# A change to a kernel

A Trainium2 kernel in raw Bass. Each change is traced through the code before it is run; then its result is given, and at the end why.

## The inputs

From the reference program:

~~~python
D_MODEL = 1024
BATCH = 1
SEQ = 512
DEPTH = 2
DEC_BATCH = 1
DEC_SEQ = 64
PAST_LEN = 128
CHUNK = 64
Q_BLOCK = 128
DSA_Q_BLOCK = 32
NORM_EPS = 1e-6
SUBLN_EPS = 1e-5
N_EVEN = (DEPTH + 1) // 2
N_ODD = DEPTH // 2
MLA_HEADS = 8
MLA_NOPE = 128
MLA_ROPE = 64
MLA_V = 128
Q_LORA = 384
KV_LORA = 256
ROPE_THETA = 10000.0
MLA_SCALE = (MLA_NOPE + MLA_ROPE) ** -0.5
DIFF_HEADS = 8
DIFF_DIM = 64
DIFF_SCALE = DIFF_DIM ** -0.5
DIFF_QK = DIFF_HEADS * 2 * DIFF_DIM
DSA_HEADS = 8
DSA_DIM = 128
DSA_W = DSA_HEADS * DSA_DIM
DSA_SCALE = DSA_DIM ** -0.5
IDX_HEADS = 8
IDX_DIM = 64
IDX_SCALE = IDX_DIM ** -0.5 * IDX_HEADS ** -0.5
DSA_TOPK = 256
NUM_BUCKETS = 32
MAX_DISTANCE = 128
REL_HEADS = 8
D_FF = -(-8 * D_MODEL // (3 * 256)) * 256
IN_EVEN = Q_LORA + KV_LORA + MLA_ROPE + 3 * DIFF_QK
SPLIT_EVEN = [Q_LORA, Q_LORA + KV_LORA, Q_LORA + KV_LORA + MLA_ROPE,
              Q_LORA + KV_LORA + MLA_ROPE + DIFF_QK, Q_LORA + KV_LORA + MLA_ROPE + 2 * DIFF_QK]
~~~

The reference program's inputs, by name, type and shape:

~~~text
x_prompt: float32 [1, 512, 1024]
x_sample: float32 [1, 64, 1024]
cache_mla_ckv: float32 [1, 1, 128, 256]
cache_mla_kpe: float32 [1, 1, 128, 64]
cache_diff_k: float32 [1, 1, 128, 8, 128]
cache_diff_v: float32 [1, 1, 128, 8, 128]
cache_dsa_k: float32 [1, 1, 128, 8, 128]
cache_dsa_v: float32 [1, 1, 128, 8, 128]
cache_dsa_kidx: float32 [1, 1, 128, 64]
g_attn_even: float32 [1, 1024]
w_in_even: float32 [1, 1024, 3776]
g_q_lora: float32 [1, 384]
w_q_up: float32 [1, 384, 1536]
g_kv_lora: float32 [1, 256]
w_kv_up: float32 [1, 256, 2048]
lambda_q1: float32 [1, 64]
lambda_k1: float32 [1, 64]
lambda_q2: float32 [1, 64]
lambda_k2: float32 [1, 64]
g_diff_subln: float32 [1, 128]
w_out_even: float32 [1, 2048, 1024]
g_attn_odd: float32 [1, 1024]
w_in_odd: float32 [1, 1024, 3656]
w_out_odd: float32 [1, 1024, 1024]
rel_bias_table: float32 [32, 8]
g_ffn: float32 [2, 1024]
w_gate: float32 [2, 1024, 2816]
w_up: float32 [2, 1024, 2816]
w_down: float32 [2, 2816, 1024]
g_final: float32 [1024]
~~~

## The kernel

This version passes the check below. Parts that the changes do not touch are left out, as marked.

~~~python
import math
from contextlib import ExitStack
import numpy as np
import concourse.bass as bass
from concourse import mybir
F32 = mybir.dt.float32
F32R = mybir.dt.float32r
BF16 = mybir.dt.bfloat16
ALU = mybir.AluOpType
ACT = mybir.ActivationFunctionType
P = 128
D = 1024
DT = D // P
SEQ, DEC, PAST = 512, 64, 128
CHUNK = 64
NT = SEQ + DEC
HALF = NT // 2
NK = NT + PAST
KHALF = NK // 2
QT = SEQ // P
TOK_TILES = QT + 1
NORM_EPS, SUBLN_EPS = 1e-6, 1e-5
HEADS = 8
HD = 128
Q_LORA, KV_LORA, ROPE = 384, 256, 64
QLT, KLT = Q_LORA // P, KV_LORA // P
MLA_SCALE = (HD + ROPE) ** -0.5
DIFF_DIM = 64
DIFF_SCALE = DIFF_DIM ** -0.5
DSA_SCALE = HD ** -0.5
IDX_DIM = 64
# ... lines 32 to 52 left out
    def add(self, *name):
        self.index[name] = len(self.names)
        self.names.append(name)
    def at(self, *name):
        return self.index[name]
    def made(self, *name):
        return self.index[name] + 1
def kind_of(h):
    return ("mla", "diff", "dsa")[h // HEADS]
# ... lines 62 to 88 left out
def build(nc, a, outs, scratch):
    units, acc, tr, sc, jobs = Order(), Order(), Order(), Order(), Order()
# ... lines 91 to 94 left out
    s_bank, s_prev = {}, {}
# ... lines 96 to 107 left out
    def scores(name, bank, last={}):
        sc.add(*name)
        s_bank[name] = bank
        s_prev[name] = last.get(bank)
        last[bank] = sc.made(*name)
    BIAS_AFTER = {i + 1: (2 * i, 2 * i + 1) for i in range(HEADS // 2)}
    def plan_prologue(g):
        if kind_of(g) == "mla":
# ... lines 116 to 122 stand in the diff
            for w in "qkv":
                unit(w, g, end=(w, g))
        for w in "qkv":
            group(w, g)
        jobs.add("q", g)
        jobs.add("k", g)
# ... lines 129 to 136 left out
    def plan_attention(h):
# ... lines 138 to 142 left out
        for s in range(SLOTS):
# ... lines 144 to 163 left out
            if c:
                what, k0, k1, total = c
                if k0 == 0 and what not in ("v", "ps") or (k0 == 0 and what == "v" and kind_of(g) != "mla"):
# ... lines 167 to 172 left out
                    else:
                        unit("pe", g, cols=2 * QLT * P, end=("ps", g), in_slot=True)
                if k1 == total:
                    group(what, g, use=LONG)
                    if kind_of(g) != "mla":
                        finished.append((what, g))
                    elif what in ("q", "v", "ps"):
# ... lines 180 to 187 stand in the diff
                    unit("wo", pair_out, m // 4, end=("wo", pair_out, m + 3), in_slot=True)
                if m % 4 == 3:
                    finished.append(("wo", pair_out, m // 4))
                group("wo", pair_out, m, use=SHORT)
            begins.append((("slot", h, s), len(units.names) - 1, set(used_up)))
# ... lines 193 to 204 left out
        for part, n in enumerate(PARTS):
# ... lines 206 to 224 left out
        unit(w, end=(w,))
# ... lines 226 to 255 left out
        for hh in range(HEADS):
# ... lines 257 to 300 left out
    with ctx:
        base = (nc.sbuf_base + 63) // 64 * 64
        cursor = [base]
# ... lines 304 to 308 left out
        def sb(name, shape, dt=F32):
            off = cursor[0]
            cursor[0] += size(shape, dt)
            return at(name, shape, dt, off)
        def overlay(start, *specs):
            out = []
            for name, shape, dt in specs:
                out.append(at(name, shape, dt, start))
                start += size(shape, dt)
            return out, start
# ... lines 319 to 329 left out
        sq_off = cursor[0]
        SQ, SACC = sb("SQ", [P, NT]), sb("SACC", [P, NT])
        IDN, ONES = sb("IDN", [P, P]), sb("ONES", [P, P])
        IDB = sb("IDB", [P, P], BF16)
        MROW, MONE = sb("MROW", [P, P], BF16), sb("MONE", [P, CHUNK], BF16)
# ... lines 335 to 350 left out
        BO = sb("BO", [P, 2, NT])
# ... lines 352 to 355 left out
        (COS, SIN), end = overlay(second, ("COS", [P, NT], F32), ("SIN", [P, NT], F32))
        assert end <= cursor[0]
        yq_off = cursor[0]
        YQ, YK, YV = sb("YQ", [P, NT]), sb("YK", [P, NK]), sb("YV", [P, NK])
        Qh = [sb(f"Qh{i}", [P, NT], F32R) for i in range(2)]
# ... lines 361 to 376 stand in the diff
            ("TOP8", [P, 2, 8], F32))
        assert end3 <= own
        (QIh, QIl), end3 = overlay(end3, ("QIh", [P, 4, NT], F32R), ("QIl", [P, 4, NT], F32R))
        (SCO,), e = overlay(mix_off, ("SCO", [P, 2 * P + 3 * P + 4 * P + DEC + PAST], F32))
        (XT,), e = overlay(arena, ("XT", [P, TOK_TILES, D], F32))
        nsk = max(e, arena + size([P, QLT + KLT, NT], F32) + size([P, HEADS // 2, NT], F32))
# ... lines 383 to 392 left out
        (KIF, KIC, KIh, KIl), e = overlay(
            arena, ("KIF", [P, TOK_TILES, IDX_DIM + HEADS], F32), ("KIC", [P, P], F32),
            ("KIh", [P, NK], F32R), ("KIl", [P, NK], F32R))
# ... lines 396 to 407 left out
        S = [pb("S0", 512), pb("S1", 512)]
        T = [pb("T0", 512), pb("T1", 512)]
        def sem(name):
            return ctx.enter_context(nc.semaphore(name))
        raw_in = [sem(f"raw_in{i}") for i in range(SLOTS_FFN)]
        w_hi, w_lo, w_lo_pool, w_used = sem("w_hi"), sem("w_lo"), sem("w_lo_pool"), sem("w_used")
        acc_done, acc_free = sem("acc_done"), sem("acc_free")
# ... lines 415 to 420 stand in the diff
        bias_in, kc_in, vc_in = [sem(f"bias_in{i}") for i in range(2)], sem("kc_in"), sem("vc_in")
        kf_out, vf_out, lat_out, kif_out, y_out = (sem(n) for n in ("kf_out", "vf_out", "lat_out", "kif_out", "y_out"))
        chain = sem("dve_chain")
        setup_c, setup_d = sem("setup_c"), sem("setup_d")
        xg_hi, xg_lo, sq_done, sacc = sem("xg_hi"), sem("xg_lo"), sem("sq_done"), sem("sacc")
        sum_done, sum_read, rt_done, rstd_done = (sem(n) for n in ("sum_done", "sum_read", "rt_done", "rstd_done"))
        lat_sq = sem("lat_sq")
        neg_max, exp_done, p_ready = sem("neg_max"), sem("exp_done"), sem("p_ready")
        pt_hi = sem("pt_hi")
        b_sq, rb_sqrt, o_norm, rope_sum = sem("b_sq"), sem("rb_sqrt"), sem("o_norm"), sem("rope_sum")
        sco_done, late_weighed, late_sco, sel_done = (sem(n) for n in ("sco_done", "late_weighed", "late_sco", "sel_done"))
        kidx_hi, kidx_lo = sem("kidx_hi"), sem("kidx_lo")
        sg_done, h_out, h_hi, h_lo = (sem(n) for n in ("sg_done", "h_out", "h_hi", "h_lo"))
        y_done, y_root, y_rstd = sem("y_done"), sem("y_root"), sem("y_rstd")
        y_taken = [sem(f"y_taken{c}") for c in range(2)]
        lam_dot, lam_exp, lat_ready, lat_root, rb_recip = (
            sem(n) for n in ("lam_dot", "lam_exp", "lat_ready", "lat_root", "rb_recip"))
# ... lines 438 to 444 left out
        def two(t, n=HALF):
# ... lines 446 to 448 left out
        def last_s(h):
            return sc.made("s", h, TOK_TILES - 1, 1 if kind_of(h) == "diff" else 0)
        def rows_of(t):
            return P if t < QT else DEC
        def keys_of(t):
            return P * (t + 1) if t < QT else DEC + PAST
        def q_cols(t):
            return slice(P * t, P * t + rows_of(t))
        def k_cols(t):
            return slice(0, keys_of(t)) if t < QT else slice(SEQ, NK)
        def step_of(h, t):
            return h * TOK_TILES + t
        def maps(h):
            return 2 if kind_of(h) == "diff" else 1
# ... lines 463 to 490 left out
        def _(sp):
# ... lines 492 to 494 left out
            def unit_loads(name):
# ... lines 496 to 509 left out
                hh = g % HEADS
# ... lines 511 to 526 left out
            def load_unit(*name):
# ... lines 528 to 530 left out
                if name[0] == "pe":
                    wq = a["w_q_up"][0]
                    half = ROPE // 2
                    for k in range(QLT):
                        rows = wq[k * P:(k + 1) * P, :].rearrange("p (h c) -> p h c", c=HD + ROPE)
# ... lines 536 to 643 left out
            for t in range(TOK_TILES):
# ... lines 645 to 647 left out
                sp.dma_start(dst, YT[0:rows_of(t), t, :]).then_inc(y_out, 16)
# ... lines 649 to 669 left out
        def job_of(name):
            w = name[0]
            if w == "qg":
                i = name[1]
                return YL[:, i, :], QGh[:, i, :], QGl[:, i, :]
            if w == "ckv":
# ... lines 676 to 688 stand in the diff
                n = NK if kind_of(g) == "mla" else NT
                return YK[:, 0:n], Kh[:, 0:n], Kl[:, 0:n]
            if w == "v":
                return VF[:, :, :], Vh[:, :, :], Vl[:, :, :]
            if w == "o":
                return BO[:, g % 2, :], MIXh[:, g % 2, :], MIXl[:, g % 2, :]
        def job_source(name):
            w = name[0]
            if w in ("qg", "ckv"):
                return lat_ready, jobs.made(*name)
            if w == "kpe":
                return lat_ready, jobs.made(*name)
# ... lines 701 to 708 stand in the diff
                return t_free, tr.made("v5", g)
            if w == "o":
                if kind_of(g) == "diff":
                    return o_norm, g - 7
                return acc_free, acc.made("pv", g)
        def job_room(name):
            w = name[0]
            if w == "qi":
                return s_done, last_s(15)
# ... lines 718 to 725 stand in the diff
                return (s_done, last_s(g - 1)) if g else None
            if w == "v":
                return (acc_done, acc.made("pv", g - 1)) if g else None
            if w == "o":
                before = g - g % 2 - 2
# ... lines 731 to 739 left out
        def _(pe):
# ... lines 741 to 747 left out
            def k_tile(out, wh, wl, col, m, xh, xl, first, last, width=HALF):
                lh, ll = wh[:, col:col + m], wl[:, col:col + m]
# ... lines 750 to 759 left out
            def norm_sum(i):
                if i:
                    pe.wait_ge(s_free, last_s(23 if i == 3 else 15))
# ... lines 763 to 776 left out
            def rotate_to_tokens(name):
                n = tr.at(*name)
                if n >= 2:
# ... lines 780 to 786 stand in the diff
                pe.wait_ge(x_in[2 * m // DT], 32)
                out = open_pair("x", m)
                for t in range(QT):
                    pe.transpose(out[:, t * P:(t + 1) * P], XT[:, t, m * P:(m + 1) * P], IDN[:, :])
                pe.transpose(out[:, SEQ:NT], XT[0:DEC, QT, m * P:(m + 1) * P], IDN[0:DEC, 0:DEC]).then_inc(acc_done, 1)
# ... lines 792 to 794 left out
            pe.matmul(out[0:HEADS, SEQ:REL], TAB[:, :], OH[:, SEQ:REL], start=True, stop=True).then_inc(acc_done, 1)
            for i in range(QLT + KLT):
# ... lines 797 to 799 left out
                for h in BIAS_AFTER.get(i, ()):
                    pe.wait_ge(v_ld, 16)
                    out = open_pair("bias", h)
                    pe.matmul(out[:, 0:SEQ], JREV[:, :], NSK[:, h, :], start=True, stop=True).then_inc(acc_done, 1)
# ... lines 804 to 841 left out
            def keys_to_tokens(g):
                out = rotate_to_tokens(("kc", g))
                pe.wait_ge(kc_in, 16 * (g - 7))
                pe.transpose(out[:, 0:P], KC[:, :], IDN[:, :]).then_inc(t_done, 1)
# ... lines 846 to 850 left out
            def values_to_tokens(h):
# ... lines 852 to 858 left out
                if kind_of(h) == "mla":
                    pe.transpose(out[:, P:2 * P], YV[:, NT:NK], IDN[:, :]).then_inc(t_done, 1)
                else:
                    pe.transpose(out[0:DEC, P:2 * P], YK[:, SEQ:NT], IDN[:, :]).then_inc(t_done, 1)
            def head_scores(h, t):
                kind, r, w = kind_of(h), rows_of(t), keys_of(t)
                qh, ql = Qh[h % 2], Ql[h % 2]
# ... lines 866 to 893 stand in the diff
                        if h == 16:
                            pe.wait_ge(sel_done, IDX_TILES.index(t) + 1)
                        if t < QT:
                            masks = [(slice(0, w), IDB[:, 0:r], SEL[:, first:first + n])]
                        else:
# ... lines 899 to 905 stand in the diff
                            for cols, mask_left, mask_right in masks:
                                pe.matmul(out[0:r, cols], mask_left, mask_right, start=False, stop=False)
                    ins.then_inc(s_done, 1)
# ... lines 909 to 919 left out
            def weighted_values(h):
                out = open_pair("pv", h)
                pe.wait_ge(t_free, tr.made("p", h, QT))
                pe.wait_ge(job_lo, jobs.made("v", h))
# ... lines 924 to 1008 left out
            def prologue(g):
                if kind_of(g) == "mla":
# ... lines 1011 to 1015 left out
                    pe.wait_ge(job_lo, jobs.made("ckv", KLT - 1))
                    pe.wait_ge(t_free, tr.made("cc"))
# ... lines 1018 to 1036 left out
            for t in range(TOK_TILES):
                out = rotate_to_tokens(("ki", t))
                r, n = rows_of(t), IDX_DIM + HEADS
                pe.transpose(out[0:r, 0:n], YK[0:n, t * P:t * P + r], IDN[0:n, 0:n]).then_inc(t_done, 1)
            pe.wait_ge(job_lo, jobs.made("qi", 3))
            pe.wait_ge(kidx_lo, 2)
# ... lines 1043 to 1060 stand in the diff
            def turn_result(t, c):
                n, r = tr.at("y", t, c), rows_of(t)
                if t:
                    pe.wait_ge(y_taken[c], t)
                else:
                    pe.wait_ge(t_free, n - 1)
# ... lines 1067 to 1084 left out
        def _(act):
            def unit_hi(name):
# ... lines 1087 to 1089 left out
                room = split_unit_room(name)
                if room:
                    act.wait_ge(*room)
                act.activation(WH[slot][:, 0:n], RAW[slot][:, 0:n], ACT.Copy).then_inc(w_hi, 1)
# ... lines 1094 to 1099 stand in the diff
                if name[0] == "v" and kind_of(name[1]) != "mla":
                    act.wait_ge(vc_in, 16 * (name[1] - 7))
                room = job_room(name)
                if room:
                    act.wait_ge(*room)
                act.activation(hi, src, ACT.Copy).then_inc(job_hi, 1)
            def x_tile(m, norm, gcol, x_made):
                act.wait_ge(*x_made)
                if norm < 4:
                    act.activation(XGh[:, m, :], X[:, m, :], ACT.Copy, scale=GV[:, gcol + m:gcol + m + 1]).then_inc(xg_hi, 1)
# ... lines 1110 to 1159 left out
            def exponents(h, t):
                kind, r, w = kind_of(h), rows_of(t), keys_of(t)
# ... lines 1162 to 1174 left out
            def turned_hi(h, t):
# ... lines 1176 to 1182 left out
                else:
                    act.activation(PSh[0:DEC, 0, :], out[0:DEC, 0:DEC], ACT.Copy)
                    act.activation(PSh[:, 1, :], out[:, DEC:2 * DEC], ACT.Copy).then_inc(pt_hi, 1)
            def b_square(h):
# ... lines 1187 to 1189 left out
                act.activation(SQ[:, :], BO[:, h % 2, :], ACT.Square).then_inc(b_sq, 1)
# ... lines 1191 to 1193 left out
            def attention(h):
                g, p = None if last_of_layer(h) else h + 1, finished_pair(h)
                for s in range(SLOTS):
# ... lines 1197 to 1206 left out
                    if s == 2:
                        job("v", h)
                    if s == 7 and g is not None and kind_of(g) != "mla":
                        cached_keys_hi(g)
                    begin("slot", h, s)
# ... lines 1212 to 1218 stand in the diff
                    job("o", p + 1)
            def tail(h, norm):
                if kind_of(h) == "diff":
# ... lines 1222 to 1230 left out
            def ffn(layer):
                norm = 2 * layer + 2
                root(2 * layer + 1)
                for part, n in enumerate(PARTS):
# ... lines 1235 to 1239 left out
                    with act.Fori(0, n // 2) as i:
                        for j in range(4):
# ... lines 1242 to 1245 left out
                            act.activation(WH[slot][:, :], RAW[slot][:, :], ACT.Copy).then_inc(w_hi, 1)
# ... lines 1247 to 1250 left out
                            else:
                                act.wait_ge(h_out, FREE + h0 + q + 1 + 2 * i)
                                act.activation(HHh[:, bass.ds(2 * i + q, 1), :], HF[:, q:q + 1, :], ACT.Copy).then_inc(h_hi, 1)
                    w0 = used_halves(layer, part)
                    def down(i, is_last=False):
                        for j in range(4):
# ... lines 1257 to 1259 left out
                            else:
# ... lines 1261 to 1267 left out
                                act.activation(WH[slot][:, 0:c], RAW[slot][:, 0:c], ACT.Copy).then_inc(w_hi, 1)
                            if part == 1 and j % 2:
# ... lines 1270 to 1273 left out
                                act.activation(SQ[:, :], tile, ACT.Square).then_inc(sq_done, 1)
                                if norm < 4:
                                    act.activation(XGh[:, bass.ds(m, 1), :].rearrange("p a n -> p (a n)"), tile, ACT.Copy,
# ... lines 1277 to 1283 stand in the diff
            job("k", 0)
            for h in LAYER_HEADS[0]:
                attention(h)
# ... lines 1287 to 1294 left out
            act.activation(KIh[0:IDX_DIM, 0:NT], YK[0:IDX_DIM, 0:NT], ACT.Copy).then_inc(kidx_hi, 1)
            act.activation(KIh[IDX_DIM:2 * IDX_DIM, 0:NT], YK[0:IDX_DIM, 0:NT], ACT.Copy).then_inc(kidx_hi, 1)
            act.wait_ge(t_done, tr.made("kic"))
            act.activation(KIh[:, NT:NK], T[tr.at("kic") % 2][:, 0:P], ACT.Copy).then_inc(pt_hi, 1)
            act.wait_ge(t_free, tr.made("ki", QT))
            act.dma_start(outs["dsa_kidx_prompt"].rearrange("(t p) d -> p t d", p=P), KIF[:, 0:QT, 0:IDX_DIM]).then_inc(kif_out, 16)
            act.dma_start(outs["dsa_kidx_sample"], KIF[0:DEC, QT, 0:IDX_DIM]).then_inc(kif_out, 16)
            n = 0
            for t in IDX_TILES:
                for hh in range(HEADS):
                    r, w = rows_of(t), keys_of(t)
                    act.wait_ge(s_done, sc.made("i", t, hh))
# ... lines 1307 to 1311 left out
                    act.activation(SX[hh % 2][0:r, 0:w], S[hh % 2][0:r, 0:w], ACT.Relu).then_inc(s_free, 1)
# ... lines 1313 to 1340 left out
        def _(dve):
            steps = [0]
            def link(ins):
                steps[0] += 1
                ins.then_inc(chain, 1)
                dve.wait_ge(chain, steps[0])
# ... lines 1347 to 1419 left out
            for stored in bias_st:
                dve.wait_ge(stored, 16 * HEADS // 2)
            dve.wait_ge(r_in, 16 * 6)
            dve.wait_ge(acc_done, acc.made("kp"))
            dve.tensor_tensor(two(YQ[:, :]), halves(pair(acc.at("kp"))), two(COS[:, :]), ALU.mult).then_inc(acc_free, 1)
# ... lines 1425 to 1439 left out
            dve.tensor_tensor(BO[:, 0, :], YQ[:, :], RSTD[:, :], ALU.mult).then_inc(lat_ready, 1)
            link(dve.reciprocal(RSTDQ[:, :], RSTDQ[:, :]))
            link(dve.tensor_tensor(COS[:, :], COS[:, :], RSTDQ[:, :], ALU.mult))
            link(dve.tensor_tensor(SIN[:, :], SIN[:, :], RSTDQ[:, :], ALU.mult))
            out = T[tr.at("cc") % 2]
# ... lines 1445 to 1451 stand in the diff
                    r = rows_of(t)
                    dve.wait_ge(t_done, tr.made("lat", t))
                    dve.tensor_copy(CKF[0:r, t, :], T[tr.at("lat", t) % 2][0:r, 0:KV_LORA + ROPE]).then_inc(t_free, 1)
            def write_projection(g, what):
# ... lines 1456 to 1469 stand in the diff
                    elif what == "pe":
                        ins = dve.tensor_tensor(two(YQ[:, :]), halves(out), two(COS[:, :]), ALU.mult)
                    elif what == "ps":
                        ins = dve.tensor_tensor(two(YK[:, 0:NT]), halves(out), two(SIN[:, :]), ALU.mult)
                    else:
                        ins = dve.tensor_copy(two((YK, YV)[what == "v"][:, :], KHALF), khalves(out))
                else:
                    dst = {"q": YQ[:, :], "k": YK[:, 0:NT], "v": YV[:, 0:NT]}[what]
                    if kind == "dsa" and what == "q":
                        ins = dve.scalar_tensor_tensor(out=two(dst), in0=halves(out), scalar=DSA_SCALE / DIFF_SCALE,
                                                       in1=two(RSTD[:, :]), op0=ALU.mult, op1=ALU.mult)
# ... lines 1481 to 1486 stand in the diff
            def cached_keys_lo(g):
                dve.wait_ge(pt_hi, turned.made("kc", g))
                dve.tensor_tensor(Kl[:, NT:NK], T[tr.at("kc", g) % 2][:, 0:P], Kh[:, NT:NK].bitcast(F32),
                                  ALU.subtract).then_inc(t_free, 1)
            def take_keys(g):
# ... lines 1492 to 1494 left out
                dve.tensor_copy(KF[:, 0:QT, :], T[tr.at("k", g) % 2][:, :].rearrange("p (t d) -> p t d", t=QT)).then_inc(t_free, 1)
            def stored_before(g):
                return g - 8
            def take_values(h):
                dve.wait_ge(t_done, tr.made("v", h))
                if h:
                    dve.wait_ge(job_lo, jobs.made("v", h - 1))
                if h > 8:
                    dve.wait_ge(vf_out, 16 * 2 * stored_before(h))
                dve.tensor_copy(VF[:, 0:QT, :], T[tr.at("v", h) % 2][:, :].rearrange("p (t d) -> p t d", t=QT)).then_inc(t_free, 1)
# ... lines 1505 to 1507 left out
                if kind_of(h) == "mla":
                    dve.tensor_copy(VF[:, TOK_TILES, :], out[:, P:2 * P]).then_inc(t_free, 1)
                else:
                    dve.tensor_copy(KF[0:DEC, QT, :], out[0:DEC, P:2 * P]).then_inc(t_free, 1)
            def row_maxima(h, t):
                kind, r, w, n = kind_of(h), rows_of(t), keys_of(t), step_of(h, t)
# ... lines 1514 to 1517 left out
                for m in range(maps(h)):
# ... lines 1519 to 1521 left out
                    before = exp_before[h, t, m]
# ... lines 1523 to 1599 left out
            def attention(h):
                g, p = None if last_of_layer(h) else h + 1, finished_pair(h)
                for s in range(SLOTS):
# ... lines 1603 to 1623 left out
                    if s == 7 and g is not None and kind_of(g) != "mla":
                        cached_keys_lo(g)
                        take_keys(g)
# ... lines 1627 to 1632 stand in the diff
                    b_norm(p)
            def tail(h, norm):
                take_output(h)
                if kind_of(h) == "diff":
# ... lines 1637 to 1647 left out
            def ffn(layer):
                norm = 2 * layer + 2
                rstd(2 * layer + 1)
                for part, n in enumerate(PARTS):
# ... lines 1652 to 1654 left out
                    with dve.Fori(0, n // 2) as i:
                        for j in range(4):
# ... lines 1657 to 1659 left out
                            dve.tensor_tensor(WL[slot][:, :], RAW[slot][:, :], WH[slot][:, :].bitcast(F32),
                                              ALU.subtract).then_inc(w_lo, 1)
# ... lines 1662 to 1668 left out
                    def down(i, is_last=False):
                        for j in range(4):
# ... lines 1671 to 1673 left out
                            else:
# ... lines 1675 to 1677 left out
                                dve.tensor_tensor(WL[slot][:, 0:c], RAW[slot][:, 0:c], WH[slot][:, 0:c].bitcast(F32),
                                                  ALU.subtract).then_inc(w_lo, 1)
                            if j % 2:
# ... lines 1681 to 1691 left out
                                if part == 1 and norm < 4:
                                    dve.wait_ge(xg_hi, XFIN * norm + q + 1 + 2 * i)
                                    dve.scalar_tensor_tensor(
# ... lines 1695 to 1698 left out
                                        op0=ALU.mult, op1=ALU.subtract).then_inc(xg_lo, 1)
                    loop_down(dve, down, layer, part)
            def prologue(g):
                begin("pe", g)
# ... lines 1703 to 1709 stand in the diff
                write_projection(g, "k")
                write_projection(g, "v")
            prologue(0)
# ... lines 1713 to 1717 left out
            for i in range(4):
                begin("qi", i)
                if i >= 2:
                    dve.wait_ge(job_lo, jobs.made("qi", i - 2))
# ... lines 1722 to 1728 left out
            dve.tensor_tensor(KIl[0:IDX_DIM, 0:NT], YK[0:IDX_DIM, 0:NT], KIh[0:IDX_DIM, 0:NT].bitcast(F32),
                              ALU.subtract).then_inc(kidx_lo, 1)
            dve.wait_ge(kidx_lo, 1)
            dve.tensor_copy(KIl[IDX_DIM:2 * IDX_DIM, 0:NT], KIl[0:IDX_DIM, 0:NT].bitcast(F32)).then_inc(kidx_lo, 1)
            dve.wait_ge(pt_hi, turned.made("kic"))
            dve.tensor_tensor(KIl[:, NT:NK], T[tr.at("kic") % 2][:, 0:P], KIh[:, NT:NK].bitcast(F32), ALU.subtract).then_inc(t_free, 1)
            for t in range(TOK_TILES):
                r = rows_of(t)
                dve.wait_ge(t_done, tr.made("ki", t))
                dve.tensor_copy(KIF[0:r, t, :], T[tr.at("ki", t) % 2][0:r, 0:n]).then_inc(t_free, 1)
# ... lines 1739 to 1742 left out
            for t in EARLY_TILES:
                r, score = rows_of(t), score_of(t)
                for hh in range(HEADS):
# ... lines 1746 to 1749 left out
                    else:
                        ins = dve.scalar_tensor_tensor(out=score, in0=relu, scalar=WIDX[0:r, t, hh:hh + 1], in1=score,
# ... lines 1752 to 1787 left out
        def _(pool):
            def begin(*place):
                for name in splits[place]:
                    if by_pool(name):
                        slot, n = slot_of[name], unit_cols[name]
                        pool.wait_ge(w_hi, units.made(*name))
                        pool.tensor_tensor(WL[slot][:, 0:n], RAW[slot][:, 0:n], WH[slot][:, 0:n].bitcast(F32),
                                           ALU.subtract).then_inc(w_lo_pool, 1)
            def job(*name):
                src, hi, lo = job_of(name)
                pool.wait_ge(job_hi, jobs.made(*name))
                pool.tensor_tensor(lo, src, hi.bitcast(F32), ALU.subtract).then_inc(job_lo, 1)
# ... lines 1800 to 1805 left out
                    else:
                        pool.wait_ge(sacc, n)
                        pool.tensor_tensor(SACC[:, :], SACC[:, :], squares_of(norm, m), ALU.add).then_inc(sacc, 1)
# ... lines 1809 to 1814 stand in the diff
            for s in (sg_done, h_out, h_lo):
                pool.memset(SEED[:, :], 0.0).then_inc(s, FREE)
                pool.wait_ge(s, FREE)
            add_squares(0)
            for h in range(HEADS):
                pool.wait_ge(bias_made, h + 1)
                pool.dma_start(scratch["bias"][h], STAGE[h % 2][:, :]).then_inc(bias_st[h % 2], 16)
            begin("kp")
            begin("ks")
            for i in range(QLT):
                job("qg", i)
            for i in range(KLT):
                job("ckv", i)
            job("kpe")
            def load_bias(h):
                if h in (8, 9):
                    pool.wait_ge(s_done, last_s(7))
                    for stored in bias_st:
                        pool.wait_ge(stored, 16 * HEADS // 2)
                else:
                    pool.wait_ge(s_free, last_s(h - 2))
                pool.dma_start(MH[h % 2][:, :], scratch["bias"][h % HEADS]).then_inc(bias_in[h % 2], 16)
# ... lines 1837 to 1842 stand in the diff
                pool.wait_ge(job_lo, jobs.made("v", g - 1))
                src = a["cache_diff_v"] if kind_of(g) == "diff" else a["cache_dsa_v"]
                pool.dma_start(VF[:, TOK_TILES, :], src[0, 0, :, g % HEADS, :]).then_inc(vc_in, 16)
# ... lines 1846 to 1852 stand in the diff
                    c = chunks(g)[s] if g is not None else None
                    if s == 0 and p is not None and kind_of(p) != "diff":
                        job("o", p)
# ... lines 1856 to 1864 stand in the diff
                            load_bias(8)
                            load_bias(9)
                        if kind_of(h) != "mla" and h + 2 < len(ALL_HEADS):
# ... lines 1868 to 1919 left out
            for t in LATE_TILES:
                r, score = rows_of(t), score_of(t)
                for hh in range(HEADS):
# ... lines 1923 to 1927 left out
                    else:
                        ins = pool.tensor_tensor(score, score, term, ALU.add)
# ... lines 1930 to 1966 left out
def kernel(**inputs):
# ... lines 1968 to 1975 left out
    rows = {"prompt": SEQ, "sample": DEC}
# ... lines 1977 to 1989 left out
~~~

## The check

Each version is built for the chip and then run in the instruction-level simulator with its race detector on. The run must end, and the outputs must be finite and agree with the reference within bounds. A version can fail by a data race, a semaphore race, a deadlock, NaN or inf, wrong values, a read of memory that it has not written, or a refusal by the build. The simulator fills memory that was never written with NaN and refuses most reads of bytes that still belong to an earlier tile. The race detector takes semaphore waits and drains, with what follows from them, as order. Queue order serves between TensorE's matmuls and transposes, except in the row-tile case below; on another engine it does not order a compute instruction's write after an earlier compute instruction's read, whatever the distance. It also counts as data races, when nothing orders them, two engines on one PSUM bank and 32-partition quadrant, reads included; two matmuls from different row tiles of one tiling mode into one bank and quadrant; and two Pool instructions in which different Q7 cores both read or both write the same 16 partitions, the cores being counted from each operand's start partition. A wait on an engine's compute instruction covers its earlier compute instructions. Most reads of SBUF or PSUM bytes last written under another tensor's name are refused, padding included.

## Change 1, to the kernel above

~~~diff
--- before.py
+++ after.py
@@ -116,7 +116,6 @@
             unit("pe", g, cols=2 * QLT * P, end=("ps", g))
             group("pe", g)
             group("ps", g)
-            jobs.add("pe", g)
             unit("q", g, cols=QLT * P, end=("q", g))
             unit("kv", g, cols=2 * KLT * P, end=("v", g))
         else:
@@ -180,8 +179,6 @@
                         finished.append(({"v": "kv", "ps": "pe"}.get(what, what), g))
                     if what in ("q", "k"):
                         jobs.add(what, g)
-                    if what == "ps":
-                        jobs.add("pe", g)
             if out_tile(h, s):
                 pair_out, m = out_tile(h, s)
                 if m % 4 == 0:
@@ -361,16 +358,22 @@
         Ql = [sb(f"Ql{i}", [P, NT], F32R) for i in range(2)]
         Kh, Kl = sb("Kh", [P, NK], F32R), sb("Kl", [P, NK], F32R)
         Vh, Vl = sb("Vh", [P, TOK_TILES + 1, HD], F32R), sb("Vl", [P, TOK_TILES + 1, HD], F32R)
-        VF, KF, KC = sb("VF", [P, TOK_TILES + 1, HD]), sb("KF", [P, TOK_TILES, HD]), sb("KC", [P, HD])
+        VF = sb("VF", [P, TOK_TILES + 1, HD])
+        keys_off = cursor[0]
+        KF, KC = sb("KF", [P, TOK_TILES, HD]), sb("KC", [P, HD])
         extras = cursor[0]
-        (KPEh, KPEl), end = overlay(extras, ("KPEh", [P, NK], F32R), ("KPEl", [P, NK], F32R))
+        (KPEh, KPLE), end = overlay(extras, ("KPEh", [P, NK], F32R), ("KPLE", [P, NK], F32R))
+        (KPLO,), e = overlay(keys_off, ("KPLO", [P, NK], F32R))
+        assert e <= cursor[0]
+        KPL = (KPLE, KPLO)
         (MH0, MH1), end2 = overlay(extras, ("MH0", [P, BIAS_W], F32), ("MH1", [P, BIAS_W], F32))
         MH = (MH0, MH1)
         extras2 = max(end, end2)
         (QGh, QGl, CKh, CKl), end = overlay(
             extras2, ("QGh", [P, QLT, NT], F32R), ("QGl", [P, QLT, NT], F32R),
             ("CKh", [P, KLT, NK], F32R), ("CKl", [P, KLT, NK], F32R))
-        (QPh, QPl), e = overlay(sq_off, ("QPh", [P, NT], F32R), ("QPl", [P, NT], F32R))
+        (QPE, QPO), e = overlay(sq_off, ("QPE", [P, NT], F32R), ("QPO", [P, NT], F32R))
+        QP = (QPE, QPO)
         (RB,), e = overlay(extras2, ("RB", [P, 2, NT], F32))
         (SEL, WIDX, TOP8), end3 = overlay(
             extras2, ("SEL", [P, 3 * P + 2 * P + 4 * P + 192], BF16), ("WIDX", [P, TOK_TILES, HEADS], F32),
@@ -415,6 +418,7 @@
         t_done, t_free = sem("t_done"), sem("t_free")
         s_done, s_free = sem("s_done"), sem("s_free")
         job_hi, job_lo = sem("job_hi"), sem("job_lo")
+        pe_hi, pe_lo = sem("pe_hi"), sem("pe_lo")
         x_in, c_in, b_in, r_in, cc_in = [sem(f"x_in{i}") for i in range(2)], sem("c_in"), sem("b_in"), sem("r_in"), sem("cc_in")
         v_st, v_ld, bias_st = sem("v_st"), sem("v_ld"), [sem(f"bias_st{i}") for i in range(2)]
         bias_made = sem("bias_made")
@@ -676,13 +680,11 @@
                 i = name[1]
                 return YL[:, QLT + i, :], CKh[:, i, 0:NT], CKl[:, i, 0:NT]
             if w == "kpe":
-                return BO[:, 0, :], KPEh[:, 0:NT], KPEl[:, 0:NT]
+                return BO[:, 0, :], KPEh[:, 0:NT], KPLE[:, 0:NT]
             if w == "qi":
                 i = name[1]
                 return BO[:, i % 2, :], QIh[:, i, :], QIl[:, i, :]
             g = name[1]
-            if w == "pe":
-                return YQ[:, :], QPh[:, :], QPl[:, :]
             if w == "q":
                 return YQ[:, :], Qh[g % 2][:, :], Ql[g % 2][:, :]
             if w == "k":
@@ -701,8 +703,6 @@
             if w == "qi":
                 return acc_free, acc.made(*name)
             g = name[1]
-            if w == "pe":
-                return rope_sum, g // 2 + 1
             if w in ("q", "k"):
                 return acc_free, acc.made(w, g)
             if w == "v":
@@ -718,8 +718,6 @@
             if w in ("qg", "ckv", "kpe"):
                 return None
             g = name[1]
-            if w == "pe":
-                return (s_done, last_s(g - 1)) if g else None
             if w == "q":
                 return (s_done, last_s(g - 2)) if g >= 2 else None
             if w == "k":
@@ -780,7 +778,7 @@
                     pe.wait_ge(t_free, n - 1)
                 return T[n % 2]
             pe.wait_ge(c_in, 16 * 9)
-            pe.wait_ge(setup_c, 6)
+            pe.wait_ge(setup_c, 7)
             out = open_pair("gv")
             pe.transpose(out[0:P, 0:NG], GR[0:NG, :], IDN[0:NG, 0:NG]).then_inc(acc_done, 1)
             for m in range(DT):
@@ -866,28 +864,33 @@
                 if t == 0:
                     pe.wait_ge(job_lo, jobs.made("k", h))
                     if kind == "mla":
-                        pe.wait_ge(job_lo, jobs.made("pe", h - h % 2))
+                        pe.wait_ge(pe_lo, h // 2 + 1)
                     else:
                         pe.wait_ge(t_free, tr.made("kc", h))
-                for m in range(maps(h)):
-                    name = ("s", h, t, m)
+                qc, kc = q_cols(t), k_cols(t)
+                if kind == "diff":
+                    for m in range(2):
+                        if s_prev["s", h, t, m]:
+                            pe.wait_ge(s_free, s_prev["s", h, t, m])
+                    for i, (left, right) in enumerate(((qh, Kh), (qh, Kl), (ql, Kh))):
+                        for m in range(2):
+                            rows, out = slice(DIFF_DIM * m, DIFF_DIM * (m + 1)), S[s_bank["s", h, t, m]]
+                            ins = pe.matmul(out[0:r, 0:w], left[rows, qc], right[rows, kc], start=(i == 0), stop=(i == 2))
+                            if i == 2:
+                                ins.then_inc(s_done, 1)
+                        if i == 0 and t < QT:
+                            for m in range(2):
+                                rows, out = slice(DIFF_DIM * m, DIFF_DIM * (m + 1)), S[s_bank["s", h, t, m]]
+                                pe.matmul(out[0:r, w - CHUNK:w], MROW[rows, :], MONE[rows, :], start=False, stop=False)
+                else:
+                    name = ("s", h, t, 0)
                     if s_prev[name]:
                         pe.wait_ge(s_free, s_prev[name])
                     out = S[s_bank[name]]
-                    if kind == "diff":
-                        rows = slice(DIFF_DIM * m, DIFF_DIM * (m + 1))
-                    else:
-                        rows = slice(0, P)
-                    qc, kc = q_cols(t), k_cols(t)
-                    groups = [(qh[rows, qc], ql[rows, qc], Kh[rows, kc], Kl[rows, kc])]
-                    low = DIFF_DIM * m
+                    products = [(qh[:, qc], Kh[:, kc]), (qh[:, qc], Kl[:, kc]), (ql[:, qc], Kh[:, kc])]
                     if kind == "mla":
-                        low = ROPE * (h % 2)
-                        rows = slice(low, low + ROPE)
-                        groups.append((QPh[rows, qc], QPl[rows, qc], KPEh[rows, kc], KPEl[rows, kc]))
-                    products = []
-                    for lh, ll, rh, rl in groups:
-                        products += [(lh, rh), (lh, rl), (ll, rh)]
+                        rotated = QP[h % 2][:, qc]
+                        products += [(rotated, KPEh[:, kc]), (rotated, KPL[h % 2][:, kc])]
                     masks = []
                     if kind == "dsa" and t > 0:
                         first, n = sel_cols(t)
@@ -899,7 +902,7 @@
                             masks = [(slice(0, DEC), IDB[0:r, 0:r], SEL[0:r, first + PAST:first + n]),
                                     (slice(DEC, w), IDB[0:r, 0:r], SEL[0:r, first:first + PAST])]
                     elif t < QT:
-                        masks = [(slice(w - CHUNK, w), MROW[low:low + 1, :], MONE[low:low + 1, :])]
+                        masks = [(slice(w - CHUNK, w), MROW[:, :], MONE[:, :])]
                     for i, (left, right) in enumerate(products):
                         ins = pe.matmul(out[0:r, 0:w], left, right, start=(i == 0), stop=(i == len(products) - 1))
                         if i == 0:
@@ -1043,18 +1046,20 @@
             pe.wait_ge(t_free, tr.made("kic"))
             pe.wait_ge(sum_read, 3)
             for t in IDX_TILES:
-                for hh in range(HEADS):
-                    name = ("i", t, hh)
-                    pe.wait_ge(s_free, s_prev[name])
-                    out, r, w = S[hh % 2], rows_of(t), keys_of(t)
-                    rows = slice(IDX_DIM * (hh % 2), IDX_DIM * (hh % 2 + 1))
-                    qh, ql = QIh[rows, hh // 2, q_cols(t)], QIl[rows, hh // 2, q_cols(t)]
-                    spans = [(0, w, 0)] if t < QT else [(0, PAST, NT), (PAST, w, SEQ)]
+                r, w = rows_of(t), keys_of(t)
+                spans = [(0, w, 0)] if t < QT else [(0, PAST, NT), (PAST, w, SEQ)]
+                for pair_of in range(HEADS // 2):
+                    for m in range(2):
+                        pe.wait_ge(s_free, s_prev["i", t, 2 * pair_of + m])
                     for c0, c1, k0 in spans:
                         kc = slice(k0, k0 + c1 - c0)
-                        for part, (left, right) in enumerate(((qh, KIh), (qh, KIl), (ql, KIh))):
-                            ins = pe.matmul(out[0:r, c0:c1], left, right[rows, kc], start=(part == 0), stop=(part == 2))
-                    ins.then_inc(s_done, 1)
+                        for part, (left, right) in enumerate(((QIh, KIh), (QIh, KIl), (QIl, KIh))):
+                            for m in range(2):
+                                rows = slice(IDX_DIM * m, IDX_DIM * (m + 1))
+                                ins = pe.matmul(S[m][0:r, c0:c1], left[rows, pair_of, q_cols(t)], right[rows, kc],
+                                                start=(part == 0), stop=(part == 2))
+                                if part == 2 and c1 == w:
+                                    ins.then_inc(s_done, 1)
             prologue(16)
             run_layer_attention(1)
             ffn(1)
@@ -1094,6 +1099,12 @@
             def begin(*place):
                 for name in splits[place]:
                     unit_hi(name)
+            def rotated_hi(g):
+                act.wait_ge(rope_sum, g // 2 + 1)
+                if g:
+                    act.wait_ge(s_done, last_s(g - 1))
+                act.activation(QPE[0:ROPE, :], YQ[0:ROPE, :], ACT.Copy)
+                act.activation(QPO[ROPE:P, :], YQ[ROPE:P, :], ACT.Copy).then_inc(pe_hi, 1)
             def job(*name):
                 src, hi, _ = job_of(name)
                 act.wait_ge(*job_source(name))
@@ -1212,7 +1223,7 @@
                     if c and c[2] == c[3] and c[0] in ("q", "k"):
                         job(c[0], g)
                     if c and c[0] == "ps":
-                        job("pe", g)
+                        rotated_hi(g)
                 if p is not None and kind_of(p) == "diff":
                     b_root(p)
                     job("o", p)
@@ -1277,7 +1288,7 @@
                                                    scale=GV[:, bass.ds(m + GOFF[norm], 1)]).then_inc(xg_hi, 1)
                     loop_down(act, down, layer, part)
             begin("pe", 0)
-            job("pe", 0)
+            rotated_hi(0)
             begin("q", 0)
             job("q", 0)
             begin("kv", 0)
@@ -1445,7 +1456,7 @@
             dve.wait_ge(pt_hi, turned.made("cc"))
             dve.tensor_tensor(CKl[:, :, NT:NK], out[:, 0:KLT * P].rearrange("p (i c) -> p i c", i=KLT),
                               CKh[:, :, NT:NK].bitcast(F32), ALU.subtract)
-            dve.tensor_tensor(KPEl[:, NT:NK], out[:, KLT * P:(KLT + 1) * P], KPEh[:, NT:NK].bitcast(F32),
+            dve.tensor_tensor(KPLE[:, NT:NK], out[:, KLT * P:(KLT + 1) * P], KPEh[:, NT:NK].bitcast(F32),
                               ALU.subtract).then_inc(t_free, 1)
             def take_latents():
                 for t in range(TOK_TILES):
@@ -1456,14 +1467,14 @@
                 kind = kind_of(g)
                 out = pair(acc.at(what, g))
                 dve.wait_ge(acc_done, acc.made(what, g))
-                if what in ("q", "pe"):
-                    before = last_split(("q", "pe", "kpe"), what, g)
+                if what in ("pe", "ps"):
+                    dve.wait_ge(job_lo, jobs.made({"pe": "q", "ps": "k"}[what], g) if g else jobs.made("kpe"))
+                if what in ("q", "k"):
+                    before = last_split((what, "kpe"), what, g)
                     if before:
                         dve.wait_ge(job_lo, before)
-                if what in ("k", "ps"):
-                    before = last_split(("k", "pe", "kpe"), "pe" if what == "ps" else what, g)
-                    if before:
-                        dve.wait_ge(job_lo, before)
+                if what == "q" and g <= HEADS:
+                    dve.wait_ge(pe_lo, max(1, (g + 1) // 2))
                 if kind == "mla":
                     if what == "q":
                         ins = dve.tensor_tensor(two(YQ[:, :]), halves(out), two(RSTDQ[:, :]), ALU.mult)
@@ -1481,6 +1492,11 @@
                     else:
                         ins = dve.tensor_tensor(two(dst), halves(out), two(RSTD[:, :]), ALU.mult)
                 ins.then_inc(acc_free, 1)
+            def rotated_lo(g):
+                dve.wait_ge(pe_hi, g // 2 + 1)
+                dve.tensor_tensor(QPE[ROPE:P, :], YQ[0:ROPE, :], QPE[0:ROPE, :].bitcast(F32), ALU.subtract)
+                dve.tensor_tensor(QPO[0:ROPE, :], YQ[ROPE:P, :], QPO[ROPE:P, :].bitcast(F32),
+                                  ALU.subtract).then_inc(pe_lo, 1)
             def last_split(kinds, *name):
                 found = [n for n in jobs.names[:jobs.at(*name)] if n[0] in kinds]
                 return jobs.made(*found[-1]) if found else None
@@ -1627,6 +1643,8 @@
                     begin("slot", h, s)
                     if c and c[2] == c[3] and s == 7:
                         write_projection(g, c[0])
+                        if kind_of(g) == "mla" and g % 2 == 0:
+                            rotated_lo(g)
                     if out_tile(h, s):
                         evacuate(("wo", *out_tile(h, s)), add_to_x(out_tile(h, s)[1]))
                 if p is not None and kind_of(p) == "diff":
@@ -1703,7 +1721,11 @@
                 write_projection(g, "pe")
                 write_projection(g, "ps")
                 begin("q", g)
-                dve.wait_ge(job_lo, jobs.made("pe", g))
+                dve.wait_ge(job_lo, jobs.made("kpe"))
+                dve.wait_ge(t_free, tr.made("cc"))
+                link(dve.tensor_copy(KPLO[ROPE:P, :], KPLE[ROPE:P, :].bitcast(F32)))
+                dve.memset(KPLE[ROPE:P, :].bitcast(F32), 0.0)
+                rotated_lo(g)
                 write_projection(g, "q")
                 take_latents()
                 begin("kv", g)
@@ -1809,6 +1831,7 @@
             pool.memset(ONES[:, :], 1.0).then_inc(setup_c, 1)
             pool.memset(MROW[:, 0:CHUNK], BIG).then_inc(setup_c, 1)
             pool.memset(MROW[:, CHUNK:P], 0.0).then_inc(setup_c, 1)
+            pool.memset(KPLO[:, :].bitcast(F32), 0.0).then_inc(setup_c, 1)
             pool.memset(MONE[:, :], 1.0).then_inc(setup_c, 1)
             pool.memset(STAT[:, :, :], 0.0).then_inc(setup_c, 1)
             pool.memset(VF[:, :, :], 0.0).then_inc(setup_c, 1)
@@ -1837,6 +1860,8 @@
             def load_cached_keys(g):
                 if g > 8:
                     pool.wait_ge(t_done, tr.made("kc", g - 1))
+                else:
+                    pool.wait_ge(s_done, last_s(g - 1))
                 src = a["cache_diff_k"] if kind_of(g) == "diff" else a["cache_dsa_k"]
                 pool.dma_start(KC[:, :], src[0, 0, :, g % HEADS, :]).then_inc(kc_in, 16)
             def load_cached_values(g):
@@ -1846,7 +1871,6 @@
             def rope(g):
                 pool.wait_ge(acc_free, acc.made("ps", g))
                 pool.tensor_tensor(YQ[:, :], YQ[:, :], YK[:, 0:NT], ALU.add).then_inc(rope_sum, 1)
-                job("pe", g)
             def attention(h):
                 g, p = None if last_of_layer(h) else h + 1, finished_pair(h)
                 for s in range(SLOTS):
@@ -1856,9 +1880,11 @@
                         job("o", p + 1)
                     if s == 2:
                         job("v", h)
-                        if g is not None and kind_of(g) != "mla":
+                        if g is not None and kind_of(h) != "mla":
                             load_cached_keys(g)
                     if s == 6:
+                        if h == 7:
+                            load_cached_keys(8)
                         if g is not None and kind_of(g) != "mla":
                             load_cached_values(g)
                         if h == 7:
~~~

### Trace

**1. Hunks in order.**
- Planning: `("pe", g)` leaves `jobs` in both places.
- Layout: `KPLE` replaces `KPEl`. `KPLO` overlays `KF`/`KC`. `QPE`/`QPO` replace `QPh`/`QPl` over `SQ`/`SACC`.
- New semaphores `pe_hi`, `pe_lo`.
- `job_of`, `job_source`, `job_room`: the `pe` arms go.
- PE: the `setup_c` wait goes 6 to 7. `head_scores` interleaves the diff maps, MLA uses 128-row rotary products, and masks use all rows.
- Index scores interleave two row tiles into `S[0]`/`S[1]`.
- ACT: `rotated_hi`, called in the slots and at the start.
- DVE: new waits in `write_projection`, `rotated_lo`, and the KPLE/KPLO set-up.
- Pool: memset of `KPLO`; cached keys of head 8 load later; `rope` loses its job.

**2. Layout.** NK = 704, so `KPLO` takes 2816 B. `KF` is 5·128·4 = 2560 B and `KC` 512 B, 3072 in all, so the assertion holds. `KPLO` covers all of `KF` and 256 B of `KC`. `QPE` and `QPO` have the shapes of `SQ` and `SACC`. Total space does not grow.

**3. Rotary arithmetic.** Even head: `QPE[0:64]` is hi(YQ[0:64]) and `QPE[64:128]` is the remainder. The old code read `KPEh` at `low = ROPE * (h % 2)`, so both halves hold the key. QPE·KPEh gives hi·hi + lo·hi. QPE·KPLE gives hi·lo plus remainder times 0, because `KPLE[ROPE:P]` is cleared. Odd head: `QPO[64:128]` is hi and `QPO[0:64]` the remainder. `KPLO[64:128]` is the key remainder and `KPLO[0:64]` the Pool zero. The three old products are all present.

**4. Initial writes.** Is every byte of KPLE/KPLO written before PE reads? Pool's job `kpe` writes `KPLE[:, 0:NT]` and DVE's `cc` part writes NT:NK. DVE then waits on `job_lo` for kpe and on `t_free` for cc. The copy into `KPLO[64:128]` is linked, so the following memset of KPLE cannot overtake its read. Pool's KPLO memset precedes job kpe on Pool, and the kpe wait covers it. `pe_lo` = 1 comes later on DVE and covers copy and memset. PE waits `pe_lo >= h // 2 + 1` = 1. Closed.

**5. Setup count.** The increments are ONES, MROW twice, KPLO, MONE, STAT, VF: seven, matching `setup_c, 7`. MROW and MONE are covered. Any other `setup_c` wait lies in lines left out.

**6. rotated_hi/lo for g = 0, 2, 6.** ACT waits `rope_sum` at 1, 2, 4. For g > 0 it also waits for the last scores of head g-1, which come after every earlier read of both QP tiles. DVE waits `pe_hi` at 1, 2, 4, inheriting that order. `pe_hi` sits on the second activation and covers the first. PE wants `pe_lo` 1,1,2,2,3,3,4,4 for h = 0..7, which matches. For the first use, `QPO` lands on `SACC`, where Pool wrote and PE's norm sum read. `rope_sum` follows Pool's additions, and it follows DVE's `acc_free` for ps, hence PE's ps matmul, issued after the norm sum whose result it needs.

**7. Operands of the DVE subtractions.** Inputs `YQ[0:ROPE]` and `QPE[0:ROPE]` both start at partition 0; the other pair starts at 64. The Trainium skill's VectorE page ties its hang to inputs starting in different quadrants; here only the output moves. For a zero memset through `bitcast(F32)` read as F32R the Trainium skill does not say anything, and no printed line forbids it.

**8. YQ and YK reuse.** Removed waits: `job_lo` on `pe` before q and k.
- `pe` waits for job `q, g`, and `ps` for `k, g`. For g = 0 both wait for kpe.
- `q` waits `pe_lo` at max(1,(g+1)//2): g=0:1, 1:1, 2:1, 3:2, 4:2, 7:4, 8:4. Since rotated_lo(2) follows q(2), the 1 at g=2 is right.
- Does `k` of g=1 overwrite YK under Pool's rope read? DVE has already waited on `pe_hi`, which follows `rope_sum`. Closed.
- Does ps destroy keys still needed? MLA values are turned from YV, and job k has been waited for.

**9. Deadlock at slot 7.** Before it waits in `rotated_lo`, DVE issues `write_projection(g, "ps")`, freeing acc. Pool's rope raises `rope_sum`, ACT raises `pe_hi`, and DVE continues. ACT's and Pool's `begin("slot", h, 7)` need splits whose DVE share precedes this point. Nothing printed before `rotated_hi` on ACT needs the DVE work behind it. Chunk order is left out; `pe` waiting on `q, g` needs q first, and `ps` waiting on `k, g` needs k first. In the prologue, `begin("q", g)` precedes the new DVE waits, and ACT's `rotated_hi(0)` needs only rope.

**10. KC and KF for head 8.** Pool at s = 6 of h = 7 waits `s_done >= last_s(7)`, then loads KC. `load_bias(8)` in the same slot already waits on that value, so a stall there is not new. PE's turn of the cached keys must come after head 7's scores in its queue; its slot is left out, but ACT and DVE consume it at s = 7. DVE's `take_keys(8)` follows `cached_keys_lo(8)`, which waits `pt_hi`, from `t_done`, from `kc_in`, from head 7's scores. The first KF write is therefore after PE's last KPLO read. For h = 8..14, s = 2 loads g = h+1 once; h = 7 is excluded there, so `16 * (g - 7)` still counts.

**11. Diff scores.** Map 0 uses rows 0:64 and map 1 rows 64:128. Could both go to one bank? Names are planned per m over two banks; the choice is left out. With alternation, 40 MLA scores precede head 8 and each diff head has 10, so the pair lands on different banks and each bank keeps one row tile. Both `s_free` waits name earlier scores, so they can be met. Each bank sees start, mask, middle, stop. `s_done` rises for m=0, then m=1; the Trainium skill's TensorE page says matmuls complete in program order.

**12. Masks.** Contraction over 64 or 128 rows multiplies BIG by 64 or 128. Only queries 0:64 on the last 64 keys are affected, since the remaining MROW columns are 0. A large negative BIG stays a mask if 128 times BIG is still finite; its value is left out. Operands are bf16 on the same partitions.

**13. Index scores.** Per pair, S[0] and S[1] are awaited, then three parts alternate. At t = QT the spans end at 128 and w = 192, so only the second span increments. Counts remain 8 per tile, in hh order. The second span's start clears bits of a finished group, not data. Row tile m always writes bank m.

**14. Weighing.** No printed line gives a fault. The riskiest new access is DVE's KF write over `KPLO`, closed by Pool's `s_done, last_s(g - 1)` wait through `kc_in`, `t_done` and `pt_hi`. Remaining doubt concerns diff bank assignment, chunk order and the builder's view of F32R zeros. The forecast is a pass.

Verdict before the run: it passes the check (chance of passing: 77 in 100).

### Result

The version passed the check. It also gave the right result on a Trainium2 chip.

## Why change 1 passed

A near version failed with a data race:

~~~text
RaceCondition: Serialization hazard (Pool instruction with Q7 core 4 reading SBUF partitions 64-79 then Pool instruction with Q7 core 0 reading SBUF partitions 64-79): the earlier instruction is Pool instruction #39 and engine Pool is only synchronized with Pool instructions through #24 when the current instruction issues; two Q7 cores both reading, or both writing, the same 16 SBUF partitions at the same time can corrupt data and hang the Pool engine (seen on trn2 hardware). Make the Pool engine wait for the earlier instruction's completion before it issues the current one.
Earlier instruction:
[cut]
~~~

From that version to this one (the hunks that bear on the fault; 4 others are left out):

~~~diff
--- before.py
+++ after.py
@@ -681,5 +681,5 @@
                 return YL[:, QLT + i, :], CKh[:, i, 0:NT], CKl[:, i, 0:NT]
             if w == "kpe":
-                return BO[:, 0, :], KPEh[:, 0:NT], None
+                return BO[:, 0, :], KPEh[:, 0:NT], KPLE[:, 0:NT]
             if w == "qi":
                 i = name[1]
@@ -1723,4 +1722,8 @@
                 write_projection(g, "ps")
                 begin("q", g)
+                dve.wait_ge(job_lo, jobs.made("kpe"))
+                dve.wait_ge(t_free, tr.made("cc"))
+                link(dve.tensor_copy(KPLO[ROPE:P, :], KPLE[ROPE:P, :].bitcast(F32)))
+                dve.memset(KPLE[ROPE:P, :].bitcast(F32), 0.0)
                 rotated_lo(g)
                 write_projection(g, "q")
@@ -1847,9 +1849,5 @@
             for i in range(KLT):
                 job("ckv", i)
-            pool.wait_ge(job_hi, jobs.made("kpe"))
-            for m, low in enumerate(KPL):
-                rows = slice(ROPE * m, ROPE * (m + 1))
-                ins = pool.tensor_tensor(low[rows, 0:NT], BO[rows, 0, :], KPEh[rows, 0:NT].bitcast(F32), ALU.subtract)
-            ins.then_inc(job_lo, 1)
+            job("kpe")
             def load_bias(h):
                 if h in (8, 9):
~~~

The place most easily broken is the split of the rotary key's low part into two full-height tiles, each of which holds it on one half of the partitions. The near version did it on Pool: `for m, low in enumerate(KPL)` with `rows = slice(ROPE * m, ROPE * (m + 1))`, so the m = 1 `pool.tensor_tensor` starts at partition 64. By the check's rule, which the message's core 0 on partitions 64-79 bears out, Q7 cores count from the operand's start partition. Core 0 then reads partitions 64-79, which core 4 reads in an earlier instruction starting at 0. Pool was synchronized with itself only through #24, and #39 was the earlier instruction. The message does not name the pair; #39 is likely a full-height `job("ckv", i)`. The m = 0 half reaches only partitions 0-63. The wait on `job_hi` is for ACT's work, not Pool's own.

Here `job("kpe")` subtracts over all 128 partitions from start 0, so in it each core keeps its own 16. The half-height work sits on DVE: `link(dve.tensor_copy(KPLO[ROPE:P, :], ...))`, then the `dve.memset` of `KPLE[ROPE:P, :]`, after waits on `job_lo` for kpe and on `t_free` for cc. `link` keeps the memset behind the copy's read. `rotated_lo` is on DVE too. The GPSIMD page says consecutive Pool instructions are no barrier between cores. This version also ran right on the chip; the near version's chip run is not shown.

The trace in hindsight. The forecast was right. Steps 4 and 8 carried most of it: the linked copy before the memset, and the `pe_lo` wait before q rewrites `YQ`, recounted as 1, 1, 1, 2, 2, 4, 4 for g = 0, 1, 2, 3, 4, 7, 8. No step asked which Q7 cores share partitions, the rule that stopped the near version; step 14 named the `KF` overlay as riskiest instead. Steps 9, 10 and 11 leaned on left-out lines for the chunk order, PE's slot for the cached keys and the choice of diff banks; step 12 left BIG's value open. The pass settles for this build and run that those hold, and that the builder takes the zero memsets of F32R tiles through `bitcast(F32)`.

To carry over. When a tile is split into partition halves, check every Pool compute instruction whose operand starts at a partition other than 0 against the Pool instructions before and after it that no wait or drain orders with it, counting the Q7 cores from each operand's start.
